# A change to a kernel

A Trainium2 kernel in Tile. Each change is traced through the code before it is run; then its result is given, and at the end why.

## The inputs

From the reference program:

~~~python
D_MODEL = 1024
BATCH = 1
SEQ = 512
DEPTH = 1
CTX_LEN = 256
GRID_W = 64
HEAD_DIM = 128
N_Q_HEADS = D_MODEL // HEAD_DIM
N_KV_HEADS = N_Q_HEADS // 4
GQA_GROUP = N_Q_HEADS // N_KV_HEADS
ROPE_AXIS_DIM = HEAD_DIM // 2
ROPE_THETA = 10000.0
Q_BLOCK = 128
CONV_DIM = D_MODEL
CONV_WIDTH = 31
PEER_HEADS = 8
PEER_N_KEYS = 128
PEER_EXPERTS = PEER_N_KEYS * PEER_N_KEYS
PEER_TOPK = 16
PEER_KEY_DIM = 256
PEER_HALF = PEER_KEY_DIM // 2
PEER_CHUNK = 128
N_MOD = 6
EPS = 1e-6
Q_W = N_Q_HEADS * HEAD_DIM
KV_W = N_KV_HEADS * HEAD_DIM
IN_SPLITS = (Q_W, Q_W + KV_W, Q_W + 2 * KV_W, Q_W + 2 * KV_W + 2 * CONV_DIM, Q_W + 2 * KV_W + 2 * CONV_DIM + D_MODEL)
IN_W = IN_SPLITS[-1] + D_MODEL
DEPTH_2 = 2
CHUNK = 64
CONV_CH = 512
CONV_WIDTH_2 = 3
GLA_HEADS = 4
GLA_DK = 64
GLA_DV = 128
GLA_KW = GLA_HEADS * GLA_DK
GLA_VW = GLA_HEADS * GLA_DV
GATE_RANK = 16
GATE_NORMALIZER = 16.0
GATE_LOG_MIN = -1.0
MIX_WIDTH = CONV_CH + GLA_VW
D_FF = 2816
N_EXPERTS = 8
TOP_K = 2
def setup_inputs(seed=0):
    out = dict(first_inputs(seed))
    for name, value in second_inputs(seed + 1).items():
        if name != "x":
            out[name + "_2"] = value
    return out
def setup_inputs(seed=0):
    import zlib
    import numpy as np
    out = dict(_drawn_inputs(seed))
    spreads = {}
    factors = {'ctx': 3.351,
     'b_mod': 2.731,
     'q_norm_g': 8.0,
     'k_norm_g': 8.0,
     'conv_b': 7.305,
     'conv_ln_b': 8.0,
     'gk_b_2': 8.0,
     'gla_norm_w_2': 8.0}
    for name, (base, spread) in spreads.items():
        noise = np.random.default_rng([zlib.crc32(name.encode()), seed]).standard_normal(out[name].shape)
        drawn = base * np.exp(spread * noise) if base else spread * noise
        out[name] = __import__('jax').numpy.asarray(drawn.astype(out[name].dtype))
    for name, factor in factors.items():
        out[name] = (out[name] * factor).astype(out[name].dtype)
    return out
~~~

## The kernel

This version passes the check below. Parts that the changes do not touch are left out, as marked.

~~~python
import math
from contextlib import ExitStack
import numpy as np
import concourse.bacc as bacc
import concourse.bass as bass
import concourse.tile as tile
from concourse import mybir
from concourse.bass_utils import run_bass_kernel_spmd
F32 = mybir.dt.float32
F32R = mybir.dt.float32r
F16 = mybir.dt.float16
BF16 = mybir.dt.bfloat16
U32 = mybir.dt.uint32
I32 = mybir.dt.int32
AF = mybir.ActivationFunctionType
OP = mybir.AluOpType
AX = mybir.AxisListType
P = 128
D = 1024
KT = 8
T = 512
NT = 4
CTX = 256
EPS = 1e-6
HALVES = slice(0, T // 2), slice(T // 2, T)
# ... lines 26 to 31 stand in the diff
    def __init__(self, ctx, tc, I):
        self.tc, self.nc, self.I = tc, tc.nc, I
        self.sb = ctx.enter_context(tc.tile_pool(name="sb", bufs=1))
        self.pp = ctx.enter_context(tc.tile_pool(name="pp", bufs=8, space=bass.MemoryType.PSUM))
        self.bg = {}
        self.last = None
        self.after = []
        self.gp = self.gv = self.mp = None
        self.nraw = 3
        self.lows = [self.nc.vector]
        self.late = self.sb
        self.places = []
        self.dr = ctx.enter_context(tc.tile_pool(name="dr", bufs=1, space=bass.MemoryType.DRAM))
        self.n = 0
        nc, sb = self.nc, self.sb
        self.cst = sb.tile([P, 4 * P + 8], F32, name="cst")
        nc.sync.dma_start(self.cst, I["cst"])
        self.ident = self.cst[:, 0:P]
        self.rot = self.cst[:, P:2 * P]
        self.iota = self.cst[:, 2 * P:3 * P]
        self.mean = self.cst[:, 3 * P:4 * P]
        self.ones = self.cst[:, 4 * P:4 * P + 1]
    def name(self, s):
        self.n += 1
        return f"{s}_{self.n}"
    def slab(self, shape, dt=F32, name="slab"):
        return self.sb.tile(shape, dt, name=self.name(name), tag="slab", bufs=8)
    def tmp(self, shape, dt=F32, name="tmp", bufs=6):
        return self.sb.tile(shape, dt, name=self.name(name), tag="tmp", bufs=bufs)
    def small(self, shape, dt=F32, name="small", bufs=8):
        return self.sb.tile(shape, dt, name=self.name(name), tag="small", bufs=bufs)
    def ps(self, shape=(P, 512), name="ps"):
        return self.pp.tile(list(shape), F32, name=self.name(name), tag="ps", bufs=8)
    def phase(self, name):
        return self.tc.tile_pool(name=name, bufs=1)
    def background(self, queue, gen, rate, later=0):
        q = self.bg.setdefault(queue, [[], 0, 0])
        q[0].append(gen)
        q[1:] = rate, later
    def pump(self, queue, n=None):
        q = self.bg[queue]
        with self.tc.high_priority(offset=-q[2]):
            for _ in range(q[1] if n is None else n):
                while q[0]:
                    if next(q[0][0], self) is not self:
                        break
                    q[0].pop(0)
    def drain(self, queue):
        while self.bg[queue][0]:
            self.pump(queue, 1)
    def raw_tile(self):
        return self.gp.tile([P, 1024], F32, name=self.name("raw"), tag="raw", bufs=self.nraw)
    def raw(self, src):
        t = self.raw_tile()
        n = src.shape[1]
        self.last = self.nc.sync.dma_start(t[:, :n], src)
        return t[:, :n]
    def raw_at(self, src, i, c0, n=1024):
        t = self.raw_tile()
        self.last = self.nc.sync.dma_start(t[:, :n], src[bass.ds(i, 1), :, c0:c0 + n].rearrange("o p n -> p (o n)"))
        return t[:, :n]
    def split(self, src, low=F32R):
        h, l = (self.places.pop(0) if self.places else None) or (
            self.sb.tile([P, 1024 if d == F32R else 2048], d, name=self.name(s), tag=s, bufs=3)
            for s, d in (("wh", F32R), ("wl", low)))
        n = src.shape[1]
        h, l = h[:, :n], l[:, :n]
        self.nc.scalar.activation(h, src, AF.Copy)
        self.lows.append(self.lows.pop(0))
        self.lows[-1].tensor_sub(l, src, f32(h))
        return h, l
# ... lines 103 to 105 left out
    def cut(self, h, l, src):
        self.nc.scalar.activation(h, src, AF.Copy)
        self.nc.vector.tensor_sub(l, src, f32(h))
    def units(self, src, nu):
        ahead = None
        for u in range(nu):
# ... lines 112 to 114 left out
            ahead = w
        yield ahead
    def mm3(self, out, ah, al, bh, bl, start, stop):
        mm = self.nc.tensor.matmul
        mm(out, ah, bh, start=start, stop=False)
        mm(out, ah, bl, start=False, stop=False)
        mm(out, al, bh, start=False, stop=stop)
    def lin(self, out, w, xh, xl, nk=KT, tick=True):
        wh, wl = w
        for k in range(nk):
            s = slice(k * P, (k + 1) * P)
            self.mm3(out, wh[:, s], wl[:, s], xh[:, k], xl[:, k], k == 0, k == nk - 1)
            if tick and k == nk // 2 - 1:
                self.half()
        if tick:
            self.tick()
    def part(self, out, w, xh, xl, s):
        wh, wl = w
# ... lines 133 to 139 left out
        for _ in last(HALVES[0]):
            pass
        done = 0
        for i, _ in enumerate(last(HALVES[1])):
# ... lines 144 to 146 left out
        for _ in range(3 - done):
# ... lines 148 to 162 left out
    def tick(self):
        self.step()
        for q in self.bg:
            self.pump(q)
    def step(self):
        self.after = [g for g in self.after if next(g, self) is not self]
    def half(self):
# ... lines 170 to 187 left out
    def rsqrt(self, src, n, scale, eps, quiet=True):
        V, G = self.nc.vector, self.nc.gpsimd
# ... lines 190 to 193 left out
        for _ in range(3):
# ... lines 195 to 204 left out
    def rstd(self, src, nk, nt, scale, eps, quiet=True):
# ... lines 206 to 212 left out
    def squares(self, x, n, nk=KT):
        acc = self.tmp([P, 512], name="sqacc")
# ... lines 215 to 222 left out
    def rms(self, x, s, then):
# ... lines 224 to 232 left out
        st = self.rstd(lambda k: sq[k][:, 0], 4, n // P, 1.0 / D, EPS)
# ... lines 234 to 247 left out
    def over(self, cvec):
        b = self.gv.tile([P, D], F32, name=self.name("over"), tag="over", bufs=1)
        for h in range(2):
            p = self.ps()
            self.spread(p, cvec[:, 4 * h:4 * h + 4], 4)
            self.nc.scalar.activation(b[:, h * 512:(h + 1) * 512], p, AF.Copy)
        return b
    def gemv(self, src, f0, nf, over, out, bias):
        V = self.nc.vector
        b = over()
        for f in range(f0, f0 + nf):
            r = self.raw_tile()
            self.nc.sync.dma_start(r, src[f - f0])
            V.scalar_tensor_tensor(r, r, 1.0, b, OP.mult, OP.mult, accum_out=out[:, f:f + 1])
            if f % 4 == 3:
                s = slice(f - 3, f + 1)
                V.tensor_add(out[:, s], out[:, s], bias[:, s])
            yield
    def setup(self):
        nc, sb, I = self.nc, self.sb, self.I
# ... lines 268 to 275 left out
        self.halves = self.v("halves")
# ... lines 277 to 280 left out
    def v(self, key):
        a, n = VEC[key]
        return self.vec[:, a:a + n]
# ... lines 284 to 295 left out
def ending(N, W, xh, xl, add):
# ... lines 297 to 301 left out
    def last(s):
# ... lines 303 to 313 left out
def mixer1(N):
    nc, I, sb = N.nc, N.I, N.sb
    V, A, PE, G = nc.vector, nc.scalar, nc.tensor, nc.gpsimd
# ... lines 317 to 320 left out
    ph = es.enter_context(N.phase("conv"))
# ... lines 322 to 325 left out
    mods = sb.tile([P, 48], F32, name="mods")
# ... lines 327 to 340 left out
    def mod_multiplied(c):
        acc = [N.tmp([P, 512], name="modacc") for _ in range(2)]
# ... lines 343 to 363 left out
    acc = N.squares(x, T)
    mod(2)
    st = N.rstd(lambda k: acc, 1, NT, 1.0 / D, EPS, quiet=False)
    next(st)
    late = mod_multiplied(0)
# ... lines 369 to 384 left out
    def gemv(f0, f1):
        return N.gemv(I["w_mod2"][f0 - 16:f1 - 16], f0, f1 - f0, lambda: cb, mods, N.v("b_mod"))
    W = N.units(I["w_in"], 44)
# ... lines 388 to 390 left out
    waiting = [4]
# ... lines 392 to 421 left out
    def context():
        acc = N.squares(ctx_, CTX)
        yield
        yield
        st = N.rstd(lambda k: acc, 1, CTX // P, 1.0 / D, EPS)
# ... lines 427 to 449 left out
        for i, n, at, rope, h, l in items:
# ... lines 451 to 480 left out
    for t in range(6):
        ah, al, o = (hxh, hxl, t * P) if t < 4 else (hch, hcl, (t - 4) * P)
        pv = N.ps()
# ... lines 484 to 492 left out
    for h0, h1, slot in ((0, 2, 2), (2, 6, 4), (6, 8, 2)):
        ss = N.ps()
        items = []
        for h in range(h0, h1):
            pq = N.ps()
            N.lin(pq, next(W), hxh, hxl)
            i, at = slot + h - h0, 4 * (h - h0)
# ... lines 500 to 503 left out
    scale = float(np.float32(128 ** -0.5))
    bufr = N.slab([P, 3072], F32R, "attnr")
    pts = bufr.rearrange("p (a s t) -> p a s t", a=2, s=6)
    def scores(h, qt):
# ... lines 508 to 516 left out
        for i in range(2):
            A.activation(e[:, i * 384:(i + 1) * 384], sc[i][:, :384], AF.Exp, bias=m[:, 2:3], scale=scale,
                         accum_out=m[:, 3 + i:4 + i])
        V.tensor_add(m[:, 5:6], m[:, 3:4], m[:, 4:5])
        V.reciprocal(m[:, 6:7], m[:, 5:6])
        A.activation(e, e, AF.Copy, scale=m[:, 6:7])
        return h, qt, e
    def values(h, qt, e):
        for i in range(2):
            tp = N.ps()
            for s in range(3):
                ss = slice((3 * i + s) * P, (3 * i + s + 1) * P)
                PE.transpose(tp[:, s * P:(s + 1) * P], e[:, ss], N.ident)
            o = (slice(None), slice(3 * i, 3 * i + 3), slice(qt % 2 * P, qt % 2 * P + P))
            N.cut(pts[:, 0][o], pts[:, 1][o], tp[:, :384].rearrange("p (s t) -> p s t", s=3))
# ... lines 532 to 538 left out
    def attention():
        work = [(h, qt) for h in range(8) for qt in range(NT)]
        st, done = [], None
# ... lines 542 to 555 left out
    N.lows = [G, V]
# ... lines 557 to 566 left out
    def convnorm():
        mb = N.ps()
        PE.matmul(mb, N.mean, csum, start=True, stop=True)
# ... lines 570 to 580 left out
        st = N.rstd(lambda k: csum, 1, NT, 1.0 / D, EPS, quiet=False)
# ... lines 582 to 598 left out
    N.drain("conv")
    if norm:
        N.follow(delayed(delayed(norm)))
    N.lows = [V]
    N.background("gemv", gemv(24, 40), 1)
    Wa, Wc, Wo = N.units(I["w_attn_o"], 8), N.units(I["w_conv_o"], 8), N.units(I["w_out"], 8)
    ya = N.slab([P, 8, T], F32, "ya")
# ... lines 606 to 619 left out
    for c in range(8):
# ... lines 621 to 624 left out
        N.lin(pc, next(Wc), cvh, cvl)
        V.tensor_mul(t, t, pc)
        V.tensor_add(t, t, ya[:, c])
        N.cut(meh[:, c], mel[:, c], t)
    x = load_x(N)
    def add(c, p, s):
        V.scalar_tensor_tensor(x[:, c, s], p, mods[:, 16 + c:17 + c], x[:, c, s], OP.mult, OP.add)
    last = ending(N, Wo, meh, mel, add)
    N.drain("gemv")
    return x, mods, gemv(40, 48), last
def peer(N, x, mods, last, gem=()):
    nc, I, sb = N.nc, N.I, N.sb
    V, A, PE, G = nc.vector, nc.scalar, nc.tensor, nc.gpsimd
    NEXP = 128
    xd = N.dr.tile([P, KT, T], F32, name="xd")
    sm = sb.tile([P, 8], F32, name="sm2")
    V.scalar_tensor_tensor(sm, mods[:, 32:40], 1.0, N.v("norm2_g"), OP.add, OP.mult)
    hh, hl = N.slab([P, KT, T], F32R, "h2h"), N.slab([P, KT, T], F32R, "h2l")
    def norm(s):
        nc.sync.dma_start(xd[:, :, s], x[:, :, s])
        yield from N.rms(x, s, lambda s: N.modulate(x[:, :, s], sm, mods[:, 24:32], hh[:, :, s], hl[:, :, s]))
    N.settle()
    lead = N.seam(last, norm, (0, 4, 7))
    keys = N.slab([P, 16, P], F32, "keys")
    nc.sync.dma_start(keys.rearrange("p a n -> p (a n)"), I["peer_keys"])
    sc = [N.slab([P, 2, 16, P], F32, "psc") for _ in range(2)]
    tk = N.slab([P, 4096], F32, "tk")
    top = tk[:, 0:1024].rearrange("p (t a k) -> p t a k", t=4, a=16)
    idx = tk[:, 1024:2048].bitcast(U32).rearrange("p (t a k) -> p t a k", t=4, a=16)
    idf = tk[:, 2048:3072].rearrange("p (t a k) -> p t a k", t=4, a=16)
    cand = [tk[:, 3072 + 400 * i:3472 + 400 * i].rearrange("p (h c) -> p h c", h=8) for i in range(2)]
    rest = tk[:, 3872:4000]
    def top16(vals, ids, src, n, work):
        V.max(vals[:, 0:8], src)
        V.max_index(ids[:, 0:8], vals[:, 0:8], src)
        V.match_replace(work[:, :n], vals[:, 0:8], src, -3.0e38)
        V.max(vals[:, 8:16], work[:, :n])
        V.max_index(ids[:, 8:16], vals[:, 8:16], work[:, :n])
    def half_scores(a, q):
        yield
        p = N.ps()
        for t in range(NT):
            PE.matmul(p[:, t * P:(t + 1) * P], q[:, t * P:(t + 1) * P], keys[:, a], start=True, stop=True)
        for i in range(2):
            A.activation(sc[i][:, :, a], p[:, i * 256:(i + 1) * 256].rearrange("p (t n) -> p t n", t=2), AF.Copy)
        with N.tc.high_priority(offset=-150):
            for t in range(NT):
                top16(top[:, t, a], idx[:, t, a], sc[t // 2][:, t % 2, a], P, rest)
    W = N.units(I["peer_wq"], 16)
    first = lead(W, 3, hh, hl)
    for a in range(16):
        if a < len(first):
            pq = first[a]
        else:
            pq = N.ps()
            N.lin(pq, next(W), hh, hl)
        q = N.tmp([P, 512], name="pq")
        A.activation(q, pq, AF.Copy)
        N.follow(half_scores(a, q))
    pk = N.slab([P, 4096], F32, "pk")
# ... lines 685 to 752 stand in the diff
        def of(n):
            return wij[:, n, 8 * q:8 * q + 8].unsqueeze(2).to_broadcast(PAIRS)
        yield o
        V.tensor_tensor(w[3], key, of(3), OP.is_equal)
        V.tensor_tensor(w[0], w[3], of(0), OP.mult)
        yield
        V.tensor_tensor(w[1], w[3], of(1), OP.mult)
# ... lines 760 to 775 stand in the diff
                p = N.ps()
                for t in range(4):
# ... lines 778 to 825 stand in the diff
                for b in range(2):
# ... lines 827 to 858 stand in the diff
    return x, last
ALPHA = float(4.0 ** 0.25)
LN_EPS = 1e-5
NF = 22
def modulation(N, l):
    if not hasattr(N, "c2s"):
# ... lines 865 to 871 stand in the diff
    N.modulate(x, A, B, h, l)
    for k in range(KT):
        N.nc.gpsimd.tensor_scalar(x[:, k], x[:, k], C[:, k:k + 1], Dc[:, k:k + 1], OP.mult, OP.add)
def enter(N, x, last, m2):
    V = N.nc.vector
    c = columns(N, 3, "en")
    fg = N.v("final_norm_g")
    V.scalar_tensor_tensor(c[:, 0:8], m2[:, 8:16], 1.0, fg, OP.add, OP.mult)
    V.tensor_scalar(c[:, 8:16], fg, ALPHA, None, OP.mult)
# ... lines 881 to 884 left out
    return uh, ul, N.seam(last, lambda s: N.rms(x, s, then), (0, 3, 5))
def norm_fm(N, x, acc, s, then):
    V, A, PE, G = N.nc.vector, N.nc.scalar, N.nc.tensor, N.nc.gpsimd
    n = s.stop - s.start
    mb = N.ps()[:, :n]
    PE.matmul(mb, N.mean, acc[:, s], start=True, stop=True)
    sq = []
    for k in range(0, KT, 2):
# ... lines 893 to 896 left out
        G.tensor_add(t[:, 0], t[:, 0], t[:, 1])
        sq.append(t)
    yield
    st = N.ps()
    for i, t in enumerate(sq):
        for j in range(n // P):
            PE.matmul(st[:, j:j + 1], t[:, 0, j * P:(j + 1) * P], N.ones, start=i == 0 and j == 0, stop=i == 3,
                      skip_group_check=True)
    r = N.rsqrt(st[:, :n // P], n // P, 1.0 / D, LN_EPS)
# ... lines 906 to 911 left out
def residual(N, x, p, g1p, k, acc, s):
    N.nc.vector.scalar_tensor_tensor(x[:, k, s], p, g1p, x[:, k, s], OP.mult, OP.add)
    if k == 0:
        N.nc.gpsimd.tensor_scalar(acc[:, s], x[:, k, s], 1.0, 1.0, OP.mult, OP.mult)
    else:
        (N.nc.vector if k >= 6 else N.nc.gpsimd).tensor_add(acc[:, s], acc[:, s], x[:, k, s])
def mixer2(N, l, x, uh, ul, lead, m2):
    nc, I, sb = N.nc, N.I, N.sb
    V, A, PE, G = nc.vector, nc.scalar, nc.tensor, nc.gpsimd
    W = N.units(I[f"w_in{l}"], 25)
# ... lines 922 to 926 left out
    p, *pk = lead(W, 5, uh, ul)
    pk, pq = pk[:2], pk[2:]
    gl = N.tmp([P, 512], name="glow")
    A.activation(gl, p, AF.Copy)
    dec = sb.tile([P, 2, 8], F32, name=N.name("dec"), tag="dec", bufs=1)
    def gates():
        ps = [N.ps() for _ in range(2)]
        m = [N.tmp([P, 512], name="gm") for _ in range(2)]
        e = aux[:, 6:8]
        for j in range(2):
            b = N.v(f"gk_b{l}")[:, j:j + 1]
            PE.matmul(ps[j], N.gk2(l)[0:16, j * P:(j + 1) * P], gl[0:16], start=True, stop=True)
            V.tensor_scalar(m[j], ps[j], b, 0.0, OP.add, OP.min)
            A.activation(e[:, j], ps[j], AF.Abs, bias=b)
        A.activation(e, e, AF.Exp, scale=-1.0)
        A.activation(e, e, AF.Ln, bias=1.0)
# ... lines 943 to 963 left out
        for _ in range(3):
# ... lines 965 to 973 left out
    pv = [N.ps() for _ in range(NT)]
# ... lines 975 to 999 left out
    st = N.slab([P, 2, 8, 256], F32, "gst")
    scm = N.slab([P, 2, 4, 512], F32, "scm")
    on = scm[:, 1]
    def states():
        for c in range(8):
            for j in range(2):
                if c == 0:
                    G.memset(st[:, j, 0], 0.0)
                if c < 7:
                    p = N.ps()
                    PE.matmul(p[:, :256], kt[:, c // 2, j, c % 2], vt[:, c // 2, j * 256:(j + 1) * 256], start=True, stop=True)
                    V.scalar_tensor_tensor(st[:, j, c + 1], st[:, j, c], dec[:, j, c:c + 1], p[:, :256], OP.mult, OP.add)
            if c % 2:
                yield
    def scores():
        G.memset(scm[:, 0], 0.0)
        for t in range(NT):
            p = N.ps()
            ts = slice(t * P, (t + 1) * P)
            for h in range(4):
                PE.matmul(p[:, h * P:(h + 1) * P], kin[:, h // 2, ts], qin[:, h, ts], start=True, stop=True)
            V.copy_predicated(scm[:, 0, t], N.causal, p)
            yield
    def heads():
        for h in range(4):
            o = N.ps()
            for t in range(NT):
                ts = slice(t * P, (t + 1) * P)
                PE.matmul(o[:, ts], vt[:, t, h * P:(h + 1) * P], scm[:, 0, t, h * P:(h + 1) * P], start=t == 0, stop=True,
                          skip_group_check=True)
                for c in range(2):
                    cs = slice(t * P + c * 64, t * P + c * 64 + 64)
                    hs = slice(h % 2 * P, h % 2 * P + P)
                    PE.matmul(o[:, cs], st[:, h // 2, 2 * t + c, hs], qin[:, h, cs], start=False, stop=True,
# ... lines 1034 to 1043 left out
            N.cut(yh[:, 4 + h], yl[:, 4 + h], on[:, h])
            yield
    for h in range(4):
        p = N.ps()
        N.lin(p, next(W), uh, ul)
# ... lines 1049 to 1054 left out
    cw = N.v(f"conv_w{l}")
    N.background("pe_heads", heads(), 1)
    for c in range(4):
        pc = N.ps()
        N.lin(pc, next(W), uh, ul)
        cc = N.tmp([P, 512], name="cc")
        A.activation(cc, pc, AF.Copy)
        ph = N.ps()
        N.lin(ph, next(W), uh, ul)
        z = N.tmp([P, 512], name="z")
        V.tensor_mul(z, cc, ph)
        V.tensor_scalar(cc, z, cw[:, 3 * c + 2:3 * c + 3], 1.0, OP.mult, OP.mult)
        for j in (1, 0):
            s = 2 - j
            V.scalar_tensor_tensor(cc[:, s:], z[:, :T - s], cw[:, 3 * c + j:3 * c + j + 1], cc[:, s:], OP.mult, OP.add)
        pb = N.ps()
        N.lin(pb, next(W), uh, ul)
# ... lines 1072 to 1077 stand in the diff
    return acc, ending(N, N.units(I[f"w_out{l}"], 8), yh, yl,
                       lambda c, p, s: residual(N, x, p, g1p[:, c:c + 1], c, acc, s))
def next_input(N, x, acc, last, stages, g, b, sc, sh):
    V = N.nc.vector
    c = columns(N, 4, "ni")
    V.scalar_tensor_tensor(c[:, 0:8], sc, 1.0, g, OP.add, OP.mult)
    V.scalar_tensor_tensor(c[:, 8:16], sc, 1.0, b, OP.add, OP.mult)
    V.tensor_add(c[:, 8:16], c[:, 8:16], sh)
    V.tensor_scalar(c[:, 16:24], g, ALPHA, None, OP.mult)
# ... lines 1087 to 1090 left out
    return uh, ul, N.seam(last, lambda s: norm_fm(N, x, acc, s, then), stages)
def ffn(N, x, uh, ul, lead, m2):
    nc, I = N.nc, N.I
    V, A = nc.vector, nc.scalar
    Wg, Wu = N.units(I["ffn_gate"], NF), N.units(I["ffn_up"], NF)
    W = (next(w) for _ in range(NF) for w in (Wg, Wu))
    first = lead(W, 5, uh, ul)
    xd = N.dr.tile([P, KT * T], F32, name="xd2")
    nc.sync.dma_start(xd, x.rearrange("p k t -> p (k t)"))
    hh, hl = ([N.slab([P, 8, T], F32R, "ffh") for _ in range(3)] for _ in range(2))
    def product():
        if first:
            return first.pop(0)
        p = N.ps()
        N.lin(p, next(W), uh, ul)
        return p
    for f in range(NF):
# ... lines 1108 to 1110 left out
        h, l = hh[f // 8][:, f % 8], hl[f // 8][:, f % 8]
        V.tensor_mul(t, t, pu)
        N.cut(h, l, t)
# ... lines 1114 to 1117 left out
    acc = N.tmp([P, 512], name="xacc")
    def down(d, p, s, parts=range(3)):
        for i in parts:
            if (d, i) not in w:
                w[d, i] = N.split(N.raw(I["ffn_down"][d][:, i * 1024:min(NF * P, i * 1024 + 1024)]))
            wh, wl = w[d, i]
            for j in range(wh.shape[1] // P):
                f = 8 * i + j
                ws = slice(j * P, (j + 1) * P)
                N.mm3(p, wh[:, ws], wl[:, ws], hh[i][:, j, s], hl[i][:, j, s], f == 0, f == NF - 1)
            if f < NF - 1:
                yield
        if f == NF - 1:
            residual(N, x, p, g2p[:, d:d + 1], d, acc, s)
            yield
    w = {}
    for d in range(6):
        for _ in down(d, N.ps(), ALL):
            N.tick()
        w.clear()
    p6 = [N.ps()[:, :T // 2] for _ in HALVES]
    for p, s in zip(p6, HALVES):
        for _ in down(6, p, s, (0,)):
            pass
    N.tick()
    N.hold(0)
    def last(s):
# ... lines 1145 to 1152 left out
NE = 8
# ... lines 1154 to 1157 left out
def moe(N, x, acc, last, m2):
    nc, I, sb, tc = N.nc, N.I, N.sb, N.tc
    V, A, PE, G = nc.vector, nc.scalar, nc.tensor, nc.gpsimd
# ... lines 1161 to 1186 left out
    rows = N.slab([P, 4, D], F32, "rows")
    g2p = columns(N, 1, "g2p")
    V.tensor_scalar(g2p, m2[:, 40:48], 1.0, None, OP.add)
    for i, src in enumerate((g2p, N.v("ln2_g1"), N.v("ln2_b1"))):
# ... lines 1191 to 1196 left out
    def to_tokens(dst, src, ts=range(NT)):
# ... lines 1198 to 1204 left out
    at = [0]
# ... lines 1206 to 1228 left out
        early = 4 if s is HALVES[1] else 0
# ... lines 1230 to 1240 left out
    halves = [norm(s) for s in HALVES]
    N.seam(last, lambda s: halves[HALVES.index(s)], (0, 4, 7))
    for _ in range(3):
# ... lines 1244 to 1246 left out
    mx, ix, e12 = area(32), area(32, U32), area(32)
# ... lines 1248 to 1264 left out
    S, before = area(24).bitcast(F16), area(24).bitcast(F16)
# ... lines 1266 to 1269 left out
    sums = area(16).bitcast(F16)
    V.tensor_add(sums, before[:, 16:48], before[:, 0:32])
    pp = N.ps()
# ... lines 1273 to 1293 left out
    at32, over = (area(32).rearrange("p (t e) -> p t e", e=NE) for _ in range(2))
# ... lines 1295 to 1305 left out
    for src, dst in ((N.iota[:, 0:NE], byrank), (n, many)):
# ... lines 1307 to 1323 left out
    gr, gw = (area(8).rearrange("p (a t) -> p a t", a=2) for _ in range(2))
# ... lines 1325 to 1343 left out
    def gather(h):
        y = N.slab([P, NT, 2, 512], name="y")
        s = slice(h * 512, (h + 1) * 512)
        for t in range(NT):
            for i in range(2):
                G.indirect_dma_start(out=y[:, t, i], out_offset=None, in_=ybuf[h],
                                     in_offset=bass.IndirectOffsetOnAxis(ap=get[:, i, t:t + 1], axis=0))
            for i in range(2):
                V.scalar_tensor_tensor(xr[t][:, s], y[:, t, i], gw[:, i, t:t + 1], xr[t][:, s], OP.mult, OP.add)
# ... lines 1353 to 1356 left out
    for place, r in enumerate(order):
        e = nc.sync.value_load(ints[0:1, r:r + 1], min_val=0, max_val=NE - 1)
        nxt = rows_in(N, order[place + 1], xbuf) if place < NE - 1 else iter(())
        late = []
        def ahead(q):
# ... lines 1362 to 1388 left out
def rows_now(N, ut, row, iota):
    n = CAPS[0]
    V, PE = N.nc.vector, N.nc.tensor
    pick = []
# ... lines 1393 to 1442 left out
def more_rows(N, r, e, gu, down, rows, xe, ybuf, ahead, behind, late):
    nc = N.nc
    V, A, PE, G = nc.vector, nc.scalar, nc.tensor, nc.gpsimd
# ... lines 1446 to 1457 left out
        ps = [N.ps(), N.ps()]
# ... lines 1459 to 1482 left out
        ps = [N.ps(), N.ps()]
# ... lines 1484 to 1497 left out
def few_rows(N, r, e, gu, down, rows, xe, ybuf, ahead, behind, late):
    nc = N.nc
    V, A, PE = nc.vector, nc.scalar, nc.tensor
# ... lines 1501 to 1504 left out
    def turn(g, m):
        p = N.ps()
        for j in range(m):
            PE.transpose(p[:, j * P:(j + 1) * P], ht[:, g + j], N.ident)
        h = hs[g // 12]
        s = slice(g % 12, g % 12 + m)
        N.cut(h[:, 0, s], h[:, 1, s], p[:, 0:m * P].rearrange("p (j t) -> p j t", t=P))
    for f in range(0, NF, 2):
        ps = N.ps()
# ... lines 1514 to 1523 left out
        pv, tv = ps.rearrange("p (f u n) -> p f u n", f=2, u=2), t[:, 0:256].rearrange("p (f n) -> p f n", f=2)
# ... lines 1525 to 1546 left out
def dense_experts(N, trips, ud, wd, rows, xr):
    nc, tc, I = N.nc, N.tc, N.I
    V, A, PE, G = nc.vector, nc.scalar, nc.tensor, nc.gpsimd
# ... lines 1550 to 1608 left out
def tiles(w, order=None):
# ... lines 1610 to 1649 left out
def halves():
    c = np.zeros((P, 4), np.float32)
    for i in range(2):
        c[i * 64:(i + 1) * 64, i] = 1.0
        c[i * 64:(i + 1) * 64, 2 + i] = 0.125
    return c
def rope_table():
    rows = T // 64
    row = np.repeat(np.arange(rows, dtype=np.float32), 64)
    col = np.tile(np.arange(64, dtype=np.float32), rows)
    inv = (np.float32(10000.0) ** (-np.arange(0, 64, 2, dtype=np.float32) / np.float32(64))).astype(np.float32)
    out = np.zeros((P, 2, T), np.float32)
    for base, pos in ((0, row), (64, col)):
        ang = (pos[None, :] * inv[:, None]).astype(np.float32)
        for half in (0, 32):
            out[base + half:base + half + 32, 0] = np.cos(ang)
            out[base + half:base + half + 32, 1] = np.sin(ang)
    return out.reshape(P, 2 * T)
def pack(a):
    a = {k: np.asarray(v) for k, v in a.items()}
    out = {"cst": constants(), "rope": rope_table()}
    cc = np.stack([a["c"][0], a["c_ctx"]], axis=1)
# ... lines 1672 to 1677 left out
    vec["halves"] = halves()
    for l in range(2):
# ... lines 1680 to 1689 left out
        out[f"w_in{l}"] = tiles(np.concatenate(order + [pad], axis=1))
        out[f"w_v{l}"] = chunks(w[:, 2048:2560])
        out[f"w_out{l}"] = tiles(a["w_out_2"][l])
        out[f"ada_w{l}"] = np.ascontiguousarray(a["ada_w_2"][l].T).reshape(48, P, D)
# ... lines 1694 to 1697 left out
    out["moe_gu"] = np.stack(gu, axis=4).reshape(NE, NF, P, 2 * D)
# ... lines 1699 to 1704 left out
    out["gk_w2"] = np.ascontiguousarray(a["gk_w2_2"].transpose(1, 0, 2)).reshape(16, 512)
# ... lines 1706 to 1708 left out
    out["ffn_down"] = np.ascontiguousarray(wd).reshape(8, P, NF * P)
    out["vec"] = np.ascontiguousarray(np.concatenate([vec[k] for k, _ in VECS], axis=1))
# ... lines 1711 to 1713 left out
    out["w_mod2"] = np.ascontiguousarray(a["w_mod"][0][:, 2 * D:].T).reshape(32, P, D)
    order = []
    for c in range(8):
        order += [12 + c, 20 + c]
        if c == EARLY - 1:
            order += [8, 9, 10, 11, *range(8)]
    order += list(range(28, 44))
    out["w_in"] = tiles(a["w_in"][0], order)
    wv = a["w_in"][0][:, 1280:1536].reshape(KT, P, 256).transpose(1, 0, 2)
    out["w_in"][1 + EARLY] = np.ascontiguousarray(wv).reshape(P, 2048)
# ... lines 1724 to 1729 stand in the diff
        out[k] = tiles(a[k][0])
    return out
def build(tc, nc, I):
    with ExitStack() as ctx:
        N = Net(ctx, tc, I)
        N.setup()
        with tc.manual_schedule(engines={mybir.EngineType.PE}):
            with tc.tile_pool(name="early", bufs=1) as N.gp:
# ... lines 1738 to 1753 stand in the diff
            acc, last = mixer2(N, 1, x, *start, m1)
            late.close()
            N.gp = N.mp = ctx.enter_context(tc.tile_pool(name="moe", bufs=1))
            N.nraw = MOE_RAW
            moe(N, x, acc, last, m1)
def kernel(**inputs):
    arrays = pack(inputs)
    nc = bacc.Bacc("TRN2", target_bir_lowering=False, num_devices=1)
    I = {k: nc.dram_tensor(f"in_{k}_dram", a.shape, F32, kind="ExternalInput").ap() for k, a in arrays.items()}
    I["out"] = nc.dram_tensor("out_0_dram", (T, D), F32, kind="ExternalOutput").ap()
# ... lines 1764 to 1767 left out
~~~

## The check

Each version is built for the chip and then run in the instruction-level simulator with its race detector on. The run must end, and the outputs must be finite and agree with the reference within bounds. A version can fail by a data race, a semaphore race, a deadlock, NaN or inf, wrong values, a read of memory that it has not written, or a refusal by the build. The simulator fills memory that was never written with NaN and refuses most reads of bytes that still belong to an earlier tile. Tile gives a tile its slot at its first write; tiles of one tag take their slots in the order in which the code first writes them, while other ready work may be reordered; a deadlock over slots is found when the kernel is built.

## Change 1, to the kernel above

~~~diff
--- before.py
+++ after.py
@@ -26,6 +26,8 @@
 ALL = slice(0, T)
 CONVW = 31
 EARLY = 2
+DN = 384
+DT = DN // P
 def f32(ap):
     return ap.bitcast(F32)
 class Net:
@@ -685,68 +687,121 @@
     parts = [pk[:, i * 512:(i + 1) * 512].rearrange("p (t h k) -> p t h k", t=4, h=8) for i in range(8)]
     best, pos, posf, eid, ew, ei, ej, ix = parts
     pos, ix = pos.bitcast(U32), ix.bitcast(I32)
-    wij = N.slab([P, 4, T, 2], F16, "wij")
     AB = [(a, 16 // (a + 1)) for a in range(8)]
-    def choose():
-        V.tensor_copy(idf, idx)
-        i0 = idf.rearrange("p t (h c) k -> p t h c k", c=2)
-        V.tensor_scalar(i0[:, :, :, 0], i0[:, :, :, 0], 128.0, None, OP.mult)
-        for t in range(NT):
-            for src, dst in ((top, cand[0]), (idf, cand[1])):
-                s = src[:, t].rearrange("p (h c) k -> p h c k", c=2)
-                o = 0
-                for a, n in AB:
-                    V.tensor_tensor(dst[:, :, o:o + n], s[:, :, 0, a:a + 1].to_broadcast([P, 8, n]), s[:, :, 1, 0:n], OP.add)
-                    o += n
-                V.tensor_tensor(dst[:, :, o:o + 8], s[:, :, 0, 8:16], s[:, :, 1, 0:1].to_broadcast([P, 8, 8]), OP.add)
+    own = N.slab([P, 4, 1024], F32, "own")
+    ox, oy = own[:, 0], own[:, 1]
+    oid, ow, oact = own[:, 2, 0:P].bitcast(I32), own[:, 2, P:2 * P], own[:, 2, 2 * P:3 * P]
+    one = own[:, 2, 3 * P:4 * P].bitcast(F32R)
+    def choose(t):
+        V.tensor_copy(idf[:, t], idx[:, t])
+        i0 = idf[:, t].rearrange("p (h c) k -> p h c k", c=2)
+        V.tensor_scalar(i0[:, :, 0], i0[:, :, 0], 128.0, None, OP.mult)
+        for src, dst in ((top, cand[0]), (idf, cand[1])):
+            s = src[:, t].rearrange("p (h c) k -> p h c k", c=2)
+            o = 0
+            for a, n in AB:
+                V.tensor_tensor(dst[:, :, o:o + n], s[:, :, 0, a:a + 1].to_broadcast([P, 8, n]), s[:, :, 1, 0:n], OP.add)
+                o += n
+            V.tensor_tensor(dst[:, :, o:o + 8], s[:, :, 0, 8:16], s[:, :, 1, 0:1].to_broadcast([P, 8, 8]), OP.add)
+        yield
+        for h in range(8):
+            w = N.tmp([P, P], name="rest")
+            top16(best[:, t, h], pos[:, t, h], cand[0][:, h], 50, w)
             yield
-            for h in range(8):
-                w = N.tmp([P, P], name="rest")
-                top16(best[:, t, h], pos[:, t, h], cand[0][:, h], 50, w)
+        V.tensor_copy(posf[:, t], pos[:, t])
+        for h in range(8):
+            for k in range(0, 16, 8):
+                w = N.tmp([P, 512], name="pick")[:, :400].rearrange("p (k c) -> p k c", c=50)
+                V.tensor_tensor(w, N.iota[:, :50].unsqueeze(1).to_broadcast([P, 8, 50]),
+                                posf[:, t, h, k:k + 8].unsqueeze(2).to_broadcast([P, 8, 50]), OP.is_equal)
+                V.tensor_tensor(w, w, cand[1][:, h].unsqueeze(1).to_broadcast([P, 8, 50]), OP.mult)
+                V.tensor_reduce(eid[:, t, h, k:k + 8], w, AX.X, OP.add)
+            yield
+        b2, w2 = best[:, t], ew[:, t]
+        V.tensor_tensor(w2, b2, b2[:, :, 0:1].to_broadcast([P, 8, 16]), OP.subtract)
+        A.activation(w2, w2, AF.Exp)
+        z = N.tmp([P, 16], name="z")
+        V.tensor_reduce(z[:, 0:8], w2, AX.X, OP.add)
+        V.reciprocal(z[:, 8:16], z[:, 0:8])
+        V.tensor_tensor(w2, w2, z[:, 8:16].unsqueeze(2).to_broadcast([P, 8, 16]), OP.mult)
+        if t == DT:
+            V.tensor_copy(oid, eid[:, t].rearrange("p h k -> p (h k)"))
+            V.tensor_copy(ow, w2.rearrange("p h k -> p (h k)"))
+        yield
+    def halves():
+        d = slice(0, DT)
+        V.tensor_copy(ix[:, d], eid[:, d])
+        xi, xj = pos.bitcast(I32)[:, d], posf.bitcast(I32)[:, d]
+        V.tensor_scalar(xi, ix[:, d], 7, None, OP.arith_shift_right)
+        V.tensor_scalar(xj, ix[:, d], 127, None, OP.bitwise_and)
+        V.tensor_copy(ei[:, d], xi)
+        V.tensor_copy(ej[:, d], xj)
+        yield
+    def sparse():
+        A.activation(one, N.ident, AF.Copy)
+        for h in range(2):
+            p = N.ps()
+            for k in range(4):
+                for i, part in enumerate((hh, hl)):
+                    PE.matmul(p[:, k * P:(k + 1) * P], part[:, 4 * h + k, DN:], one, start=i == 0, stop=i == 1)
+            A.activation(ox[:, h * 512:(h + 1) * 512], p, AF.Copy)
+        yield
+        def gather(n):
+            g = N.slab([P, 4, 1024], F32, "rows")
+            for j in range(4):
+                a = 4 * n + j
+                G.indirect_dma_start(out=g[:, j], out_offset=None, in_=I["peer_urows" if a < P else "peer_vrows"],
+                                     in_offset=bass.IndirectOffsetOnAxis(ap=oid[:, a % P:a % P + 1], axis=0))
+            return g
+        ahead = gather(0)
+        for n in range(P // 2):
+            g = ahead
+            if n < P // 2 - 1:
+                ahead = gather(n + 1)
+            for j in range(4):
+                a = 4 * n + j
+                if a < P:
+                    V.scalar_tensor_tensor(g[:, j], g[:, j], 1.0, ox, OP.mult, OP.mult, accum_out=oact[:, a:a + 1])
+                elif a == P:
+                    V.tensor_scalar(oy, g[:, j], oact[:, 0:1], None, OP.mult)
+                else:
+                    V.scalar_tensor_tensor(oy, g[:, j], oact[:, a - P:a - P + 1], oy, OP.mult, OP.add)
+                if a == P - 1:
+                    A.activation(oact, oact, AF.Gelu)
+                    V.tensor_mul(oact, oact, ow)
                 yield
-            V.tensor_copy(posf[:, t], pos[:, t])
-            for h in range(8):
-                for k in range(16):
-                    w = N.tmp([P, P], name="pick")
-                    V.scalar_tensor_tensor(w[:, :50], N.iota[:, :50], posf[:, t, h, k:k + 1], cand[1][:, h], OP.is_equal,
-                                           OP.mult, accum_out=eid[:, t, h, k:k + 1])
-                yield
-        b2, w2 = best.rearrange("p t h k -> p (t h) k"), ew.rearrange("p t h k -> p (t h) k")
-        V.tensor_tensor(w2, b2, b2[:, :, 0:1].to_broadcast([P, 32, 16]), OP.subtract)
-        A.activation(w2, w2, AF.Exp)
-        z = N.tmp([P, 64], name="z")
-        V.tensor_reduce(z[:, 0:32], w2, AX.X, OP.add)
-        V.reciprocal(z[:, 32:64], z[:, 0:32])
-        V.tensor_tensor(w2, w2, z[:, 32:64].unsqueeze(2).to_broadcast([P, 32, 16]), OP.mult)
-        V.tensor_copy(ix, eid)
-        xi, xj = pos.bitcast(I32), posf.bitcast(I32)
-        V.tensor_scalar(xi, ix, 7, None, OP.arith_shift_right)
-        V.tensor_scalar(xj, ix, 127, None, OP.bitwise_and)
-        V.tensor_copy(ei, xi)
-        V.tensor_copy(ej, xj)
-        yield
+    def sparse_add(x):
+        for h in range(2):
+            p = N.ps()
+            for k in range(4):
+                PE.transpose(p[:, k * P:(k + 1) * P], oy[:, (4 * h + k) * P:(4 * h + k + 1) * P], N.ident)
+            for k in range(4):
+                f = 4 * h + k
+                V.scalar_tensor_tensor(x[:, f, DN:], p[:, k * P:(k + 1) * P], mods[:, 40 + f:41 + f], x[:, f, DN:],
+                                       OP.mult, OP.add)
     def twice(a):
-        return a.unsqueeze(2).to_broadcast([P, T, 2])
-    def turn():
+        return a.unsqueeze(2).to_broadcast([P, DN, 2])
+    def turn(wij):
         for n, src in enumerate((ew, ei, ej)):
             p = N.ps()
-            for t in range(NT):
+            for t in range(DT):
                 PE.transpose(p[:, t * P:(t + 1) * P], src[:, t].rearrange("p h k -> p (h k)"), N.ident)
+            p = p[:, :DN]
             if n:
                 A.activation(wij[:, n + 1], twice(p), AF.Copy)
             else:
-                t = N.tmp([P, 512], name="ws")
+                t = N.tmp([P, DN], name="ws")
                 A.activation(t, p, AF.Copy, scale=32768.0)
                 A.activation(wij[:, 0], twice(t), AF.Copy)
                 V.tensor_sub(wij[:, 1], twice(t), wij[:, 0])
-    Wd = N.dr.tile([16, P, 8, 512], F32, name="Wd")
-    Gd = N.dr.tile([NEXP, P, T], F32, name="Gd")
+    Wd = N.dr.tile([16, P, DN // 32, 256], F32, name="Wd")
+    Gd = N.dr.tile([NEXP, P, DN], F32, name="Gd")
     es = ExitStack()
     ph = es.enter_context(N.phase("onehots"))
     iota = ph.tile([P, P], F16, name="iota")
     V.tensor_copy(iota, N.iota)
     PAIRS = [P, 8, P // 2, 2]
-    def onehots(q):
+    def onehots(q, wij):
         o = [ph.tile([P, 8, P], F16, name=N.name("oh"), tag=f"oh{i}", bufs=2) for i in range(4)]
         w = [a.rearrange("p t (n b) -> p t n b", b=2) for a in o]
         key = iota.rearrange("p (n b) -> p n b", b=2).unsqueeze(1).to_broadcast(PAIRS)
@@ -760,16 +815,17 @@
         V.tensor_tensor(w[2], key, of(2), OP.is_equal)
         yield
     def weigh():
-        turn()
-        yield
-        made = onehots(0)
+        wij = N.slab([P, 4, DN, 2], F16, "wij")
+        turn(wij)
+        yield
+        made = onehots(0, wij)
         o = list(made)[0]
         yield
-        for q in range(T // 8):
-            if q % 8 == 0:
-                st = [N.slab([P, 64, 64], F32, "wst") for _ in range(2)]
-            if q < T // 8 - 1:
-                made = onehots(q + 1)
+        for q in range(DN // 8):
+            if q % 4 == 0:
+                st = N.slab([P, P, 32], F32, "wst")
+            if q < DN // 8 - 1:
+                made = onehots(q + 1, wij)
                 nxt = next(made)
             for half in range(2):
                 next(made, None)
@@ -778,48 +834,49 @@
                     for i in range(2):
                         PE.matmul(p[:, t * P:(t + 1) * P], o[i][:, 4 * half + t], o[2][:, 4 * half + t],
                                   start=i == 0, stop=i == 1)
-                pv = p.rearrange("p (t i) -> p i t", t=4)
-                at = q % 8 * 8 + 4 * half
-                for i in range(2):
-                    A.activation(st[i][:, :, at:at + 4], pv[:, i * 64:(i + 1) * 64], AF.Copy, scale=1.0 / 32768.0)
-                if half and q % 8 == 7:
-                    for i in range(2):
-                        nc.sync.dma_start(Wd[i * 8:(i + 1) * 8, :, q // 8].rearrange("g j n -> j g n"),
-                                          st[i].rearrange("p (g i) t -> p g (i t)", g=8))
+                at = q % 4 * 8 + 4 * half
+                A.activation(st[:, :, at:at + 4], p.rearrange("p (t i) -> p i t", t=4), AF.Copy, scale=1.0 / 32768.0)
+                if half and q % 4 == 3:
+                    nc.sync.dma_start(Wd[:, :, q // 4].rearrange("g j n -> j g n"), st.rearrange("p (g i) t -> p g (i t)", g=16))
                 yield
             o = nxt
     N.settle()
-    N.background("choose", choose(), 2)
+    for t in (DT, *range(DT)):
+        N.background("choose", choose(t), 2, 100)
+    N.background("choose", halves(), 2, 100)
     W = N.units(I["peer_u"], NEXP)
+    due = 0.0
     for i in range(NEXP):
-        p = N.ps()
-        N.lin(p, next(W), hh, hl)
-        g = N.tmp([P, 512], name="gelu")
+        p = N.ps()[:, :DN]
+        N.lin(p, next(W), hh[:, :, :DN], hl[:, :, :DN])
+        g = N.tmp([P, DN], name="gelu")
         A.activation(g, p, AF.Gelu)
         nc.sync.dma_start(Gd[i], g)
-        if i == 48:
+        if i == 10:
+            N.bg["choose"][1] = 1
+            N.background("sparse", sparse(), 0, 300)
+        if i == 62:
             N.drain("choose")
             N.background("pe_w", weigh(), 1)
-        if i > 48 and not N.bg["pe_w"][0] and gem:
-            for e in gem:
-                N.background("gemv", e, 1)
-            gem = ()
+        if i > 10:
+            due += 0.5 if i < 112 else 2
+            N.pump("sparse", int(due))
+            due -= int(due)
     N.drain("pe_w")
     es.close()
-    ya = N.slab([P, KT, T], F32, "ya")
     for e in gem:
         N.background("gemv", e, 1)
     def weighted(g):
-        a, b = N.slab([P, 8, T], name="ga"), N.slab([P, 8, 8, 64], name="wa")
-        nc.sync.dma_start(a, Gd[8 * g:8 * g + 8].rearrange("i j t -> j i t"))
-        nc.sync.dma_start(b.rearrange("p c i t -> p (c i t)"), Wd[g].rearrange("j c n -> j (c n)"))
-        ch, cl = N.slab([P, 8, T], F32R, "ch"), N.slab([P, 8, T], F32R, "cl")
+        a, b = N.slab([P, 8, DN], F32R, name="ga"), N.slab([P, DN // 32, 8, 32], F32R, name="wa")
+        nc.sync.dma_start(f32(a), Gd[8 * g:8 * g + 8].rearrange("i j t -> j i t"))
+        nc.sync.dma_start(f32(b).rearrange("p c i t -> p (c i t)"), Wd[g].rearrange("j c n -> j (c n)"))
         for i in range(8):
-            ai = a[:, i].rearrange("p (c t) -> p c t", t=64)
-            G.tensor_mul(ai, ai, b[:, :, i])
-            N.cut(ch[:, i], cl[:, i], a[:, i])
-        return ch, cl
-    def values(g, half, ps, ch, cl, s):
+            ai = a[:, i].rearrange("p (c t) -> p c t", t=32)
+            G.tensor_mul(f32(ai), f32(ai), f32(b[:, :, i]))
+            N.cut(b[:, :, i], ai, f32(ai))
+        return b, a
+    def values(g, half, ps, ch, cl, s, first, last):
+        c = slice(s.start // 32, s.stop // 32)
         for q in range(2):
             for j in range(2):
                 vh, vl = N.split(N.raw(I["peer_v"][g, half, q][:, j * 1024:(j + 1) * 1024]))
@@ -827,32 +884,32 @@
                     i = 4 * q + 2 * j + b
                     for d in range(4):
                         w = slice(b * 512 + d * P, b * 512 + (d + 1) * P)
-                        N.mm3(ps[d], vh[:, w], vl[:, w], ch[:, i, s], cl[:, i, s], i == 0, i == 7)
+                        N.mm3(ps[d].rearrange("p (c t) -> p c t", t=32), vh[:, w], vl[:, w], ch[:, c, i],
+                              cl[:, i, s].rearrange("p (c t) -> p c t", t=32), first and i == 0, last and i == 7)
                 yield
+    sums = [N.ps()[:, :DN] for _ in range(KT)]
     for g in range(15):
         ch, cl = weighted(g)
         for half in range(2):
-            ps = [N.ps() for _ in range(4)]
-            for n, _ in enumerate(values(g, half, ps, ch, cl, ALL)):
+            for n, _ in enumerate(values(g, half, sums[4 * half:4 * half + 4], ch, cl, slice(0, DN), g == 0, g == 14)):
                 if n % 2:
                     N.tick()
-            for d in range(4):
-                k = 4 * half + d
-                if g == 0:
-                    V.tensor_copy(ya[:, k], ps[d])
-                else:
-                    V.tensor_add(ya[:, k], ya[:, k], ps[d])
+                    N.pump("sparse", 3)
     if "gemv" in N.bg:
         N.drain("gemv")
+    N.drain("sparse")
     ch, cl = weighted(15)
     x = N.slab([P, KT, T], F32, "x")
     nc.sync.dma_start(x, xd)
     for k in range(KT):
-        V.scalar_tensor_tensor(x[:, k], ya[:, k], mods[:, 40 + k:41 + k], x[:, k], OP.mult, OP.add)
+        V.scalar_tensor_tensor(x[:, k, :DN], sums[k], mods[:, 40 + k:41 + k], x[:, k, :DN], OP.mult, OP.add)
     def last(s):
+        if s is HALVES[1]:
+            sparse_add(x)
+            s = slice(s.start, DN)
         for half in range(2):
-            ps = [N.ps()[:, :T // 2] for _ in range(4)]
-            yield from values(15, half, ps, ch, cl, s)
+            ps = [N.ps()[:, :s.stop - s.start] for _ in range(4)]
+            yield from values(15, half, ps, ch, cl, s, True, True)
             for d in range(4):
                 k = 4 * half + d
                 V.scalar_tensor_tensor(x[:, k, s], ps[d], mods[:, 40 + k:41 + k], x[:, k, s], OP.mult, OP.add)
@@ -865,7 +922,9 @@
         N.c2s = N.sb.tile([P, 8], F32, name="c2s")
         N.nc.scalar.activation(N.c2s, N.v("c_2"), AF.Silu)
     m = N.sb.tile([P, 48], F32, name=f"mod2_{l}")
-    return m, N.gemv(N.I[f"ada_w{l}"], 0, 48, lambda: N.over(N.c2s), m, N.v(f"ada_b{l}"))
+    def gen(f0, f1):
+        return N.gemv(N.I[f"ada_w{l}"][f0:f1], f0, f1 - f0, lambda: N.over(N.c2s), m, N.v(f"ada_b{l}"))
+    return m, gen
 def columns(N, n, name):
     return N.sb.tile([P, 8 * n], F32, name=N.name(name), tag="cols", bufs=3)
 def derive(N, x, A, B, h, l, C, Dc):
@@ -1072,6 +1131,7 @@
         V.tensor_mul(cc, cc, pb)
         N.cut(yh[:, c], yl[:, c], cc)
     N.drain("pe_heads")
+    N.drain("gemv")
     g1p = columns(N, 1, "g1p")
     V.tensor_scalar(g1p, m2[:, 16:24], 1.0, None, OP.add)
     acc = N.tmp([P, 512], name="xacc")
@@ -1724,6 +1784,8 @@
     out["peer_keys"] = np.ascontiguousarray(a["peer_keys"][0].transpose(3, 0, 1, 2)).reshape(P, 2048)
     out["peer_wq"] = tiles(a["peer_wq"][0])
     out["peer_u"] = tiles(a["peer_u"][0].T)
+    out["peer_urows"] = np.ascontiguousarray(a["peer_u"][0])
+    out["peer_vrows"] = np.ascontiguousarray(a["peer_v"][0])
     v = a["peer_v"][0].reshape(16, 2, 4, P, 2, 512)
     out["peer_v"] = np.ascontiguousarray(v.transpose(0, 4, 1, 3, 2, 5)).reshape(16, 2, 2, P, 2048)
     for k in ("w_conv_o", "w_attn_o", "w_out"):
@@ -1738,16 +1800,17 @@
                 N.gv = N.gp
                 x, mods, late, last = mixer1(N)
                 (m0, gem0), (m1, gem1) = (modulation(N, l) for l in range(2))
-                x, last = peer(N, x, mods, last, (late, gem0))
+                x, last = peer(N, x, mods, last, (late, gem0(0, 16)))
                 start = enter(N, x, last, m0)
             late = ExitStack()
             N.gp = N.late = late.enter_context(tc.tile_pool(name="late", bufs=1))
             N.nraw = 6
             N.second()
-            acc, last = mixer2(N, 0, x, *start, m0)
             with tc.tile_pool(name="gemv", bufs=1) as N.gv:
+                N.background("gemv", gem0(16, 48), 2)
+                acc, last = mixer2(N, 0, x, *start, m0)
                 start = next_input(N, x, acc, last, (0, 4, 7), N.v("ln1_g0"), N.v("ln1_b0"), m0[:, 32:40], m0[:, 24:32])
-                N.background("gemv", gem1, 1)
+                N.background("gemv", gem1(0, 48), 1)
                 x, acc, last = ffn(N, x, *start, m0)
                 N.drain("gemv")
             start = next_input(N, x, acc, last, (0, 2, 3), N.v("ln2_g0"), N.v("ln2_b0"), m1[:, 8:16], m1[:, 0:8])
~~~

### Trace

1. Hunks in order.
 - Constants: `DN = 384`, `DT = 3`.
 - `peer`: `wij` moves into `weigh`; a slab `own` [P,4,1024] is added. `choose` becomes per-t, and `halves`, `sparse` and `sparse_add` are new. `Wd`, `Gd` and `turn` shrink to 384 tokens.
 - `weigh`: one `wst` slab per four q.
 - Expert loop: `[:, :DN]` operands, new queue "sparse", and the in-loop start of "gemv" removed.
 - `weighted` and `values`: cut in place into `b` and `a`; `sums` is eight PSUM tiles accumulated over g = 0..14, replacing `ya`.
 - `modulation` returns `gen(f0, f1)`. `mixer2` drains "gemv". `pack` adds two row tables. `build` passes `(late, gem0(0, 16))` and runs `gem0(16, 48)` in mixer2.

2. Does `choose(DT)` write `oid` before `sparse` gathers with it? Order is `(DT, *range(DT))`, so t = 3 comes first. Yields: 1 after the candidates, 8 for top16, 8 for the picks, 1 after `V.tensor_copy(oid, ...)`, 18 in all. With rate 2 a tick and `N.lin` ticking once per i, i = 0..8 gives 18 nexts. "sparse" is appended at i = 10 with rate 0 and first pumped at i > 10. The copies of `oid` and `ow` are therefore traced before the first gather.

3. Is `oact` written before `A.activation(oact, oact, AF.Gelu)`? For a = 0..127 each instruction writes `accum_out=oact[:, a:a + 1]`, and at a = 127 the Gelu follows the last of them. `oy` is first written at a == P by `tensor_scalar`, then accumulated. `ox` is written by two PSUM copies of 512. Four gathers of 1024 fp32 per "rows" slab make 16 KiB. All closed by the code's order.

4. Do the eight "slab" slots suffice? During choose the live ones are hh, hl, tk, pk, own and two rows: seven. By i = 62 tk has ended; `weigh` then adds wij, and pk ends with `turn`. Live after that: hh, hl, own, two rows, wij, wst: seven, with one spare. In the value stage hh and hl are gone; own, two rows and two pairs of a and b make seven. Sizes: wst 128·32·4 = 16 KiB, a 8·384·4 = 12 KiB, wij 6 KiB. No shortage appears.

5. `Wd` layout: q // 4 runs 0..11 and DN // 32 = 12; the stored run is (i t) = 8·32 = 256, as declared. `b` is [P,12,8,32] = 3072, matching `(c n)`. `N.cut(b[:, :, i], ai, f32(ai))` writes the high part over b after the product has read b, then the low part over ai after reading ai at the same positions. `values` takes `ch[:, c, i]` with c in 32-token chunks: 0..12 in full, 0..8 for HALVES[0], 8..12 for the slice 256..384. Shapes agree.

6. PSUM. `sums = [N.ps()[:, :DN] for _ in range(KT)]` makes eight tiles. `ps` allocates [P,512] fp32 = 2 KiB, one bank, with `bufs=8`. The Trainium skill (the PSUM page) gives 8 banks per partition, so no ninth exists. First writes: g = 0, half 0 takes sums[0..3]; half 1 takes sums[4..7]. Flags are `first and i == 0`, `last and i == 7` with first = (g == 0), last = (g == 14): one group per bank, with no foreign start in it. Last read is `V.scalar_tensor_tensor(x[:, k, :DN], sums[k], ...)`, after the g loop. From the end of g = 0 until then all eight slots are held.

7. Does anything inside that loop ask for another `ps`? `N.split`, `N.raw` and `weighted` do not. `sparse` uses `ps` only in its first step, taken in the expert loop. `N.tick()` pumps every queue at its own rate, "gemv" at rate 1. Its list is `late`, then `gem0(0, 16)`, both appended just before the loop, because the earlier append at i > 48 is removed.
 - `late` is `gemv(40, 48)` with `lambda: cb`; it needs no PSUM and yields 8 times.
 - `gem0(0, 16)` has `lambda: N.over(N.c2s)`, and `gemv` starts with `b = over()`. `over` runs `p = self.ps()` twice, with `self.spread(p, ...)` writing p.

8. Counting ticks: `values` yields 4 times per half, and ticks fall at n = 1 and 3, so 4 per g. g = 0 and g = 1 give 8 ticks, using late's 8 yields. The ninth tick is g = 2, half 0, n = 1. There `next(q[0][0], self)` returns self for late, `pop(0)` removes it, and the while loop calls next on gem0 at once. `over` then asks for a ninth "ps" tile while sums[0..7] are all live.

9. Can that tile wait harmlessly until the sums are released? Its first write needs a sums bank freed. That takes the V read after g = 14, hence the matmuls of g = 2..14. The body of `spread` is left out; if it writes with PE, `tc.manual_schedule(engines={mybir.EngineType.PE})` keeps PE in code order and those matmuls stand behind it. If another engine writes p, the cycle still closes. gem0 takes `r = self.raw_tile()`, released only by the `scalar_tensor_tensor` that reads b, and b needs p. `values` draws its weights from the same tag "raw" with a limited `nraw`, in code order. One r is taken per tick, 16 in all, so `raw` loads for later g stop once those slots fill. The matmuls of g = 2..14 then never get their weights, and the sums are never freed.

10. Would the previous version have met this? There, `ps` was four tiles per half, freed after each half by the copy or add into `ya`, and gem could start in the expert loop. The change to `sums` is what holds the banks.

11. Remaining places. `last` takes four `ps` tiles for each `half` after the sums are read; `sparse_add` takes two more. `gem0(16, 48)` is started after `N.gv` is opened, and `N.drain("gemv")` in mixer2 comes before `m2[:, 16:24]` is read. m0 columns 0..15, which `enter` needs, would come from `gem0(0, 16)`. These show no further fault.

12. Weighing: slab counts, write order and layouts close in steps 2 to 5. The ninth PSUM request at g = 2 is fixed by code order and holds on every schedule. It forms a cycle over slots, which is found at build before any simulation. The forecast is a deadlock, with the left-out body of `spread` the only unseen part, and either form of it leads to the same cycle.

Verdict before the run: it deadlocks (chance of passing: 4 in 100).

### Result

The version deadlocked.

~~~text
DeadlockException: Deadlock detected!
Tile ps_1984_13672 (needed by I-13673, InstMatmult from kernel.py::188) is waiting for a slot of tag 'ps' of pool 'pp' (bufs=8); all of that tag's slots are held by ps_1901_12911, ps_1902_12912, ps_1903_12913, ps_1904_12914, ps_1905_12915, ps_1906_12916, ps_1907_12917, ps_1908_12918.
Tile raw_2001_13829 (needed by I-13830, InstDMACopy from kernel.py::262) is waiting for a slot of tag 'raw' of pool 'early' (bufs=3); all of that tag's slots are held by raw_1986_13684, raw_1993_13750, raw_1998_13799.
Tile wh_1999_13801 (needed by I-13803, InstActivation from kernel.py::101) is waiting for a slot of tag 'wh' of pool 'sb' (bufs=3); all of that tag's slots are held by wh_1988_13692, wh_1991_13722, wh_1996_13771.
Tile wa_2078_14595 (needed by I-14597, InstDMACopy from kernel.py::872) is waiting for a slot of tag 'slab' of pool 'sb' (bufs=8); all of that tag's slots are held by ga_1975_13583, ga_2011_13928, ga_2044_14262, ga_2077_14594, own_830_6185, wa_1976_13584, wa_2012_13929, wa_2045_14263.
If the tiles on a line above must be live at the same time, raise bufs= for their tag or give some of them another tag.
  line 1827, in kernel: with tile.TileContext(nc, schedule_with_timeline_sim=True) as tc:
~~~

## Trying a fix

Steps 6 to 9 found it: `ps_1901` to `ps_1908` are `sums`, all eight slots of 'ps'; `ps_1984` is `over`'s tile for `gem0(0, 16)`, written by `InstMatmult`, and the 'raw', 'wh' and 'slab' lines follow from it. The repair takes `over`'s banks before `sums`, and likewise before mixer2.

~~~diff
--- before.py
+++ after.py
@@ -867,4 +867,5 @@
     for e in gem:
         N.background("gemv", e, 1)
+    N.pump("gemv", 9)
     def weighted(g):
         a, b = N.slab([P, 8, DN], F32R, name="ga"), N.slab([P, DN // 32, 8, 32], F32R, name="wa")
@@ -1809,4 +1810,5 @@
             with tc.tile_pool(name="gemv", bufs=1) as N.gv:
                 N.background("gemv", gem0(16, 48), 2)
+                N.pump("gemv", 1)
                 acc, last = mixer2(N, 0, x, *start, m0)
                 start = next_input(N, x, acc, last, (0, 4, 7), N.v("ln1_g0"), N.v("ln1_b0"), m0[:, 32:40], m0[:, 24:32])
~~~

Eight pumps use up `late`; the ninth ends it and runs `over` before any of `sums` is written. The 15 steps of `gem0` that remain need only 'raw' tiles, which VectorE frees without PSUM. Before mixer2 one pump does the same for `gem0(16, 48)`. The risks are a space total in the pools, a slot count in left-out parts of mixer2, and a later fault that the build never reached. A pass is more likely than not. Chance of passing: 70 in 100.

The patched version was refused by the build.

~~~text
DOES NOT COMPILE: [INTERNAL_ERROR] [NCC_INLA001] Unhandled exception with message: === BIR verification failed ===
Reason: Instruction output is consumed by FP32r matmult I-6861 but is not rounded to FP32r
Instruction: I-6869
Opcode: Activation
Instruction Source: (Activation: I-6869)Source Kernel "kernel:"File "kernel.py",line 747
Output index: 0
Argument AP:
Access Pattern: [[4096,128],[1,512]]
Offset: 0
Memory Location: {own_830_6185}@SB<0,70272>(128x16384)#Internal DebugInfo: <own_830_6185||[128, 4, 1024]>
[cut]
~~~

### A second try, on top of the first

The slot deadlock is gone; a fault that it hid now shows. The message names matmult I-6861 and Activation I-6869, which writes `own_830_6185` at offset 0, 512 wide: the first copy into `ox`. The matmul reads `one`, an F32R view at 2 * 1024 + 384 of the same slab. The bytes do not overlap, so the rule likely goes by memory location, and a location with an FP32r reader must have only rounded outputs. Hence `one` needs a tile of its own. `weighted` has the same slip: `G.tensor_mul(f32(ai), ...)` writes unrounded fp32 into `ga`, which after `N.cut` feeds the matmuls. The repair must keep the fp32 product exact, so it stays in F32 slabs and the high and low parts go to F32R slabs in the layouts that `values` reads.

~~~diff
--- before.py
+++ after.py
@@ -692,5 +692,4 @@
     ox, oy = own[:, 0], own[:, 1]
     oid, ow, oact = own[:, 2, 0:P].bitcast(I32), own[:, 2, P:2 * P], own[:, 2, 2 * P:3 * P]
-    one = own[:, 2, 3 * P:4 * P].bitcast(F32R)
     def choose(t):
         V.tensor_copy(idf[:, t], idx[:, t])
@@ -739,4 +738,5 @@
         yield
     def sparse():
+        one = N.tmp([P, P], F32R, name="one")
         A.activation(one, N.ident, AF.Copy)
         for h in range(2):
@@ -869,12 +869,13 @@
     N.pump("gemv", 9)
     def weighted(g):
-        a, b = N.slab([P, 8, DN], F32R, name="ga"), N.slab([P, DN // 32, 8, 32], F32R, name="wa")
-        nc.sync.dma_start(f32(a), Gd[8 * g:8 * g + 8].rearrange("i j t -> j i t"))
-        nc.sync.dma_start(f32(b).rearrange("p c i t -> p (c i t)"), Wd[g].rearrange("j c n -> j (c n)"))
+        a, b = N.slab([P, 8, DN], F32, name="ga"), N.slab([P, DN // 32, 8, 32], F32, name="wa")
+        nc.sync.dma_start(a, Gd[8 * g:8 * g + 8].rearrange("i j t -> j i t"))
+        nc.sync.dma_start(b.rearrange("p c i t -> p (c i t)"), Wd[g].rearrange("j c n -> j (c n)"))
+        ch, cl = N.slab([P, DN // 32, 8, 32], F32R, name="ch"), N.slab([P, 8, DN], F32R, name="cl")
         for i in range(8):
             ai = a[:, i].rearrange("p (c t) -> p c t", t=32)
-            G.tensor_mul(f32(ai), f32(ai), f32(b[:, :, i]))
-            N.cut(b[:, :, i], ai, f32(ai))
-        return b, a
+            G.tensor_mul(ai, ai, b[:, :, i])
+            N.cut(ch[:, :, i], cl[:, i].rearrange("p (c t) -> p c t", t=32), ai)
+        return ch, cl
     def values(g, half, ps, ch, cl, s, first, last):
         c = slice(s.start // 32, s.stop // 32)
~~~

Every location that an FP32r matmul reads in the changed lines is then written only by rounding outputs. In code order the value loop holds `own`, two of `rows`, `ga`, `wa`, `ch` and `cl`: seven of eight slots, each within 16 KiB. The matmuls that free the previous `ch` and `cl` come earlier in the code, so no cycle over slots arises. `one` takes a 'tmp' slot for one step. Still open are a further refusal, a race or wrong values, as nothing has run yet. Chance of passing: 77 in 100.

The patched version passed the check.

The run passes both repairs together; the patched version was not run on a chip. It does not show that the pump before mixer2, or the move of `ga` and `wa` to F32, was needed. The patch cures the deadlock. It places nine gemv steps in the code ahead of the value loop instead of on its ticks, and it gives up the cut in place. Giving `one` its own tile changes no value that the matmul reads; it only meets the build's rule. Starting `gem` inside the expert loop, as before change 1, might also serve if `over` still runs before `sums` is written. That start waits for `pe_w` to empty, which rests on the left-out body of `half`.

## Why change 1 failed

The rule, from code and message: while open accumulation groups hold every slot of a tag and `tc.manual_schedule` keeps PE in code order, a PE instruction placed ahead of their remaining matmuls must not need a new tile of that tag. Before change 1, the same `over` was safe whether its tick fell in the expert loop or among the values, because no `ps` tile was held across halves: each half's four were freed into `ya`. `gemv` calls `over` once, so its later steps need no PSUM.

The second rule, from the build's refusal: an output that the build counts as consumed by an FP32r matmul must be rounded to FP32r. It counted a write to `own` whose bytes that matmul does not read. Before change 1 `own` and `one` did not exist, and `weighted` kept the product in F32 slabs, with only the results of `N.cut` in F32R ones.

On a chip. The build stops while the instructions are being ordered, so no program exists and nothing reaches a chip.

The trace in hindsight. Steps 7 and 8 decided the deadlock: a ninth `ps` request at g = 2, half 0, n = 1, which the numbers of ga_1975, wa_1976 and ps_1984 fit: between them lie two weights of three names each and the tile `b` of `over`.

Step 9 is false in "those matmuls stand behind it" for "g = 2..14": `values` yields after its matmuls, so the first two weight tiles of g = 2, half 0 stand ahead; the block begins at the third, wh_1988. Its "The matmuls of g = 2..14 then never get their weights" is too wide as well: wh_1988, wh_1991 and wh_1996 have their slots, and the first weight tile left without one is wh_1999.

Step 9 left the body of `spread` open; the message's InstMatmult settles its PE branch. Step 11's "m0 columns 0..15, which `enter` needs" rests partly on left-out lines: only 8 to 15 are printed.

The trace named no second fault. Steps 3 and 5 checked the order of writes and the shapes in `own`, `ga` and `wa`, but not which dtype each write has beside an FP32r reader. The refusal over `own` came to light only once the deadlock was gone.

To carry over. When a change keeps accumulators in every PSUM slot across a loop, list each generator that the loop's ticks pump and count at which tick one first asks for a slot of that tag, especially where one queued generator ends and the next begins. Where a tile holds an operand of an FP32r matmul, check the dtype of every other write to that tile too.
